# A change to a kernel

A Trainium2 kernel in Tile. Each change is traced through the code before it is run; then its result is given, and at the end why.

## The inputs

From the reference program:

~~~python
D_MODEL = 1024
BATCH = 1
SEQ = 1024
DEPTH = 1
PLE_DIM = 256
D_MIX = D_MODEL
RET_HEADS = 4
RET_HEAD_DIM = 128
RET_WIDTH = RET_HEADS * RET_HEAD_DIM
RET_CHUNK = 128
MLA_HEADS = 8
MLA_NOPE_DIM = 64
MLA_ROPE_DIM = 32
MLA_QK_DIM = MLA_NOPE_DIM + MLA_ROPE_DIM
MLA_V_DIM = 64
MLA_WIDTH = MLA_HEADS * MLA_V_DIM
MLA_Q_LORA = 384
MLA_KV_LORA = 256
Q_BLOCK = 128
IN_COLS = 4 * RET_WIDTH + MLA_Q_LORA + MLA_KV_LORA + MLA_ROPE_DIM
D_FF = ((8 * D_MODEL // 3 + 255) // 256) * 256
ROPE_BASE = 10000.0
EPS = 1e-6
kernel_name = "hybrid_retention_mla_parallel_heads"
_drawn_inputs = setup_inputs
def setup_inputs(seed: int = 0) -> dict:
    key = jax.random.key(seed)
    ks = jax.random.split(key, 24)
    L = DEPTH
    def nrm(k, shape, fan_in):
        return jax.random.normal(k, shape, jnp.float32) * (fan_in ** -0.5)
    def gain(k, shape):
        return 1.0 + 0.05 * jax.random.normal(k, shape, jnp.float32)
    return {
        "x": jax.random.normal(ks[0], (BATCH, SEQ, D_MODEL), jnp.float32),
        "p": jax.random.normal(ks[1], (DEPTH, BATCH, SEQ, PLE_DIM), jnp.float32),
        "positions": jnp.broadcast_to(jnp.arange(SEQ, dtype=jnp.int32)[None], (BATCH, SEQ)),
        "pre_mix_norm": gain(ks[2], (L, D_MODEL)),
        "w_in": nrm(ks[3], (L, D_MODEL, IN_COLS), D_MODEL),
        "ret_gn_w": gain(ks[4], (L, RET_WIDTH)),
        "mla_q_norm": gain(ks[5], (L, MLA_Q_LORA)),
        "w_uq": nrm(ks[6], (L, MLA_Q_LORA, MLA_HEADS * MLA_QK_DIM), MLA_Q_LORA),
        "mla_kv_norm": gain(ks[7], (L, MLA_KV_LORA)),
        "w_ukv": nrm(ks[8], (L, MLA_KV_LORA, MLA_HEADS * (MLA_NOPE_DIM + MLA_V_DIM)), MLA_KV_LORA),
        "w_o": nrm(ks[9], (L, D_MIX, D_MODEL), D_MIX),
        "post_mix_norm": gain(ks[10], (L, D_MODEL)),
        "pre_ffn_norm": gain(ks[11], (L, D_MODEL)),
        "w_gate": nrm(ks[12], (L, D_MODEL, D_FF), D_MODEL),
        "w_up": nrm(ks[13], (L, D_MODEL, D_FF), D_MODEL),
        "w_down": nrm(ks[14], (L, D_FF, D_MODEL), D_FF),
        "post_ffn_norm": gain(ks[15], (L, D_MODEL)),
        "w_ple_proj": nrm(ks[16], (L, PLE_DIM, D_MODEL), PLE_DIM),
        "ple_norm": gain(ks[17], (L, D_MODEL)),
        "w_ple_gate": nrm(ks[18], (L, D_MODEL, D_MODEL), D_MODEL),
        "b_ple_gate": 0.02 * jax.random.normal(ks[19], (L, D_MODEL), jnp.float32),
    }
def setup_inputs(seed=0):
    import zlib
    import numpy as np
    out = dict(_drawn_inputs(seed))
    spreads = {}
    factors = {'mla_q_norm': 6.877,
     'mla_kv_norm': 4.89,
     'ple_norm': 3.624,
     'b_ple_gate': 8.0,
     'ret_gn_w': 8.0}
    for name, (base, spread) in spreads.items():
        noise = np.random.default_rng([zlib.crc32(name.encode()), seed]).standard_normal(out[name].shape)
        drawn = base * np.exp(spread * noise) if base else spread * noise
        out[name] = __import__('jax').numpy.asarray(drawn.astype(out[name].dtype))
    for name, factor in factors.items():
        out[name] = (out[name] * factor).astype(out[name].dtype)
    return out
~~~

## The kernel

This version passes the check below. Parts that the changes do not touch are left out, as marked.

~~~python
import math
from contextlib import ExitStack
import numpy as np
import concourse.bass as bass
import concourse.tile as tile
from concourse import mybir
from concourse._compat import with_exitstack
F32 = mybir.dt.float32
F32R = mybir.dt.float32r
I32 = mybir.dt.int32
BF16 = mybir.dt.bfloat16
AF = mybir.ActivationFunctionType
ALU = mybir.AluOpType
PSUM = bass.MemoryType.PSUM
DRAM = bass.MemoryType.DRAM
P = 128
S = 1024
D = 1024
NT = S // P
EPS = 1e-6
RH, RD = 4, 128
NH, NOPE, ROPE, VD = 8, 64, 32, 64
QK = NOPE + ROPE
QL, KVL = 384, 256
AW = QL + KVL + ROPE
AC = AW // 2
DFF = 2816
NF = DFF // P
NQ = NF // 2
NSLOT = 8
AB = 3
PLE = 256
SC = 1.0 / math.sqrt(QK)
PACK = {"ident": P, "inv_m": ROPE // 2, "w_qn": 3, "w_kvn": 2, "inv_r": 1, "w_gn": RH, "xi": RH, "zeta": RH, "decay": RH}
def _f32(v):
    return float(np.float32(v))
def _pieces(v, bits, n):
    out = []
    for _ in range(n - 1):
        e = math.floor(math.log2(abs(v)))
        q = 2.0 ** (e - bits + 1)
        out.append(math.floor(v / q) * q)
        v -= out[-1]
    return out + [_f32(v)]
TWO_PI = _pieces(2.0 * math.pi, 11, 3)
MAGIC = 1.5 * 2.0**23
MAGIC_HI = MAGIC * 4096.0
PI_LO = float(np.nextafter(np.float32(math.pi), np.float32(0)))
@with_exitstack
def hybrid_layer(ctx: ExitStack, tc: tile.TileContext, a: dict, out: bass.AP):
    nc = tc.nc
    act, dve, pool, pe, sp = nc.scalar, nc.vector, nc.gpsimd, nc.tensor, nc.sync
    const = ctx.enter_context(tc.tile_pool(name="const", bufs=1))
    small = ctx.enter_context(tc.tile_pool(name="small", bufs=4))
    dram = ctx.enter_context(tc.tile_pool(name="dram", bufs=1, space=DRAM))
    ps = ctx.enter_context(tc.tile_pool(name="ps", bufs=2, space=PSUM))
    psf = ctx.enter_context(tc.tile_pool(name="psf", bufs=1, space=PSUM))
    def ps2(name):
        return ps.tile([P, 2 * 512], F32, tag="s", name=name)
    def ps1(name, tag="t"):
        return (ps if tag == "t" else psf).tile([P, 512], F32, tag=tag, name=name)
    def split(hi, lo, src, scale=None, sub=dve):
        if scale is None:
            act.copy(out=hi, in_=src)
            sub.tensor_tensor(out=lo, in0=src, in1=hi.bitcast(F32), op=ALU.subtract)
        else:
            act.activation(hi, src, AF.Copy, scale=scale)
            dve.scalar_tensor_tensor(
                out=lo, in0=src, scalar=scale, in1=hi.bitcast(F32), op0=ALU.mult, op1=ALU.subtract
            )
    def products(dst, terms):
        n = 3 * len(terms)
        m = 0
        for wh, wl, xh, xl in terms:
            for l, r in ((wh, xh), (wh, xl), (wl, xh)):
                pe.matmul(dst, l, r, start=(m == 0), stop=(m == n - 1))
                m += 1
    def pair(name):
        return (ring.tile([P, S], F32R, tag="hi", name=f"hi_{name}"), ring.tile([P, S], F32R, tag="lo", name=f"lo_{name}"))
    def slot(src, n=S, name="w", sub=dve, stage=None, hl=None):
        raw = (raws.tile([P, S], F32, tag="raw", name=f"raw_{name}") if stage is None else stage)[:, :n]
        sp.dma_start(out=raw if len(src.shape) == 2 else raw.rearrange("p (b n) -> p b n", b=src.shape[1]), in_=src)
        hi, lo = pair(name) if hl is None else hl
        split(hi[:, :n], lo[:, :n], raw, sub=sub)
        return hi[:, :n], lo[:, :n]
    def scoped(stack, name, bufs=1, **kw):
        return stack.enter_context(tc.tile_pool(name=name, bufs=bufs, reuse_waits="tile", **kw))
    def rsqrt(dst, src, scale):
        dve.tensor_scalar(out=dst, in0=src, scalar1=scale, scalar2=EPS, op0=ALU.mult, op1=ALU.add)
        n = dst.shape[-1]
        pool.tensor_tensor(out=dst, in0=dst, in1=mhalf[:, :n], op=ALU.pow)
    def bcast(stack_pool, src, name):
        t = stack_pool.tile([P, D], F32, name=name, bufs=1)
        sp.dma_start(out=t, in_=src.broadcast_to([P, D]))
        return t
    pack = const.tile([P, sum(PACK.values())], F32, name="pack")
    mhalf = const.tile([P, 32], F32, name="mhalf")
    pool.memset(mhalf, -0.5)
    views, off = {}, 0
    for name, n in PACK.items():
        views[name] = pack[:, off : off + n]
        off += n
    ident, inv, wq, wkv, invr, gnw, xi, zeta, decay = views.values()
    kd = [dram.tile([NH * NOPE, S], F32, name=f"kd{i}") for i in range(2)]
    qd = [dram.tile([NH * NOPE, S], F32, name=f"qd{i}") for i in range(2)]
    qrd = [dram.tile([NH * ROPE, S], F32, name=f"qrd{i}") for i in range(2)]
    krd = [dram.tile([ROPE, S], F32, name=f"krd{i}") for i in range(2)]
    vd = dram.tile([NH, P, NT, 2 * VD], F32, name="vd")
    md = dram.tile([RH, P, S], F32, name="md")
    hd = [dram.tile([P, D], F32, name=f"hd{t}") for t in range(NT)]
    ed = [dram.tile([P, D], F32, name=f"ed{t}") for t in range(NT)]
    od = [dram.tile([P, D], F32, name=f"od{t}") for t in range(NT)]
    mo = [dram.tile([P, S], F32, name=f"mo{k}") for k in range(4)]
    ld = [dram.tile([7, P, 512], F32, name=f"ld{q}") for q in range(NQ)]
    td = [dram.tile([4, P, 512], F32, name=f"td{q}") for q in range(NQ)]
    st1 = ExitStack()
    st_b = ExitStack()
    big0 = scoped(st1, "big0")
    big1 = scoped(st_b, "big1", side="right")
    bh, bl = [[(big0, big1)[c].tile([P, 4, S], F32R, name=f"{n}{c}") for c in range(2)] for n in ("bh", "bl")]
    def bx(k, cs):
        return bh[k // 4][:, k % 4, cs], bl[k // 4][:, k % 4, cs]
    raws = scoped(st1, "raws", 4)
    ring = scoped(st1, "ring", NSLOT)
    st2 = ExitStack()
    pv = scoped(st2, "pv")
    wpre = pv.tile([P, S], F32, tag="cmask", name="wpre")
    stk = ExitStack()
# ... lines 129 to 134 left out
    cq = pa.tile([P, NT, AW], F32, name="cq")
    def to_features(src, t, tags, bh, bl):
        ts = slice(t * P, (t + 1) * P)
        for c in range(2):
            pt = ps1("ptf", tags[c])
            for i in range(4):
                k = 4 * c + i
                pe.transpose(pt[:, i * P : (i + 1) * P], src[:, k * P : (k + 1) * P], ident)
            v = pt.rearrange("p (k n) -> p k n", k=4)
            split(bh[c][:, :, ts], bl[c][:, :, ts], v)
    def load_in(t):
        xt = pa.tile([P, D], F32, name="xt", bufs=2)
        sp.dma_start(out=xt, in_=a["x"][t * P : (t + 1) * P])
        return xt
    def norm_in(t, xt):
        ss = small.tile([P, 1], F32, name="ss")
        act.activation(cq[:, t, :512].bitcast(BF16), xt, AF.Square, accum_out=ss)
        rsqrt(ss, ss, 1.0 / D)
        dve.scalar_tensor_tensor(out=xt, in0=xt, scalar=ss, in1=wpre, op0=ALU.mult, op1=ALU.mult)
        to_features(xt, t, "tt", bh, bl)
    krt = tb.tile([P, NT, ROPE], F32, name="krt")
    xt = load_in(0)
    sp.dma_start(out=wpre, in_=a["w_pre"].broadcast_to([P, D]))
    sp.dma_start(out=pack, in_=a["pack"])
    norm_in(0, xt)
    wa = []
    for i in range(0, 16, AB):
        m = min(AB, 16 - i)
        stage = tabs.tile([P, S], F32, tag=["tcos", "tsin"][i // AB - 4], name=f"raw_a{i}") if i // AB >= 4 else None
# ... lines 164 to 166 left out
    def wa_of(n, k, c):
        i = 2 * k + c
        return wa[i // AB][n][:, (i % AB) * AC : (i % AB + 1) * AC]
# ... lines 170 to 183 left out
    for t in range(NT):
# ... lines 185 to 188 left out
        pt = ps2(f"pa{t}")
        ca, cb = pt[:, 0:AC], pt[:, 512 : 512 + AC]
        for c, dst in ((0, ca), (1, cb)):
# ... lines 192 to 198 left out
        sst = small.tile([P, 3], F32, name="sst")
        dst = cq[:, t, :]
# ... lines 201 to 205 left out
        fac = small.tile([P, 2], F32, name="fac")
# ... lines 207 to 211 left out
        act.copy(out=krt[:, t, :], in_=cb[:, QL - AC + KVL : AC])
    RA, HR = RD // 2, ROPE // 2
    posi = tb.tile([P, NT], I32, name="posi")
    sp.dma_start(out=posi, in_=a["pos"])
    posf = tb.tile([P, NT], F32, name="posf")
    dve.tensor_copy(out=posf, in_=posi)
    angm, sin, cos = [tb.tile([P, NT, HR], F32, name=n) for n in ("angm", "msin", "mcos")]
# ... lines 219 to 225 left out
    mc = tb.tile([P, NT, ROPE], F32, name="mc")
    ms = tb.tile([P, NT, ROPE], F32, name="ms")
# ... lines 228 to 231 left out
    kr = tb.tile([P, NT, ROPE], F32, name="kr")
    kr2 = tb.tile([P, NT, ROPE], F32, name="kr2")
# ... lines 234 to 239 left out
    for hf in range(2):
# ... lines 241 to 250 left out
    def stage():
        stages.append([pq0, pq][len(stages) % 2])
        return [stages[-1].tile([P, S], F32R, name=n) for n in ("sth", "stl")]
    def store(dst, hl, rows):
        for d, s in zip(dst, hl):
            sp.dma_start(out=d, in_=s[:rows].bitcast(F32))
    hl = stage()
    pt = ps2("pkr")
# ... lines 259 to 263 left out
        pt = ps2(f"pk{j}")
        for hf in range(2):
# ... lines 266 to 272 left out
    def gate_early(h, tag):
        w = slot(a["w_rqkg"][h, 2], name=f"r{h}2")
        early[h] = pv.tile([P, S], F32, tag=tag, name=f"g{h}")
        for hf in range(2):
            cs = slice(hf * 512, (hf + 1) * 512)
            pt = ps1("pge")
            products(pt, [(w[0][:, k * P : (k + 1) * P], w[1][:, k * P : (k + 1) * P], *bx(k, cs)) for k in range(8)])
            act.copy(out=early[h][:, cs], in_=pt)
    gate_early(0, "va")
    for t in range(NT):
        pt = ps1("pv", "of"[t % 2])
        ts = slice(t * P, (t + 1) * P)
        products(pt, [(ct[3 + k][0][:, ts], ct[3 + k][1][:, ts], wkvs[k][0][:, 512:], wkvs[k][1][:, 512:]) for k in range(2)])
        vs = pq.tile([P, NH, 2 * VD], F32R, name="vs", bufs=2)
        split(vs[:, :, :VD], vs[:, :, VD:], pt.rearrange("p (h d) -> p h d", h=NH))
        sp.dma_start(out=vd[:, :, t, :].rearrange("h p d -> p h d"), in_=vs.bitcast(F32))
    wqs = [slot(a["w_uq"][k], 768, name=f"q{k}") for k in range(3)]
    for j in range(NH // 2):
        pt = ps2(f"pq{j}")
        for hf in range(2):
# ... lines 293 to 299 left out
    qr = pq.tile([P, NT, NH * ROPE], F32, name="qr")
    for u in range(NT // 2):
        pt = ps1("pqr", "of"[u % 2])
# ... lines 303 to 307 left out
        q2 = pq.tile([P, 2, NH * ROPE], F32, name="q2", bufs=2)
# ... lines 309 to 321 left out
        pt = ps2("pqt")
# ... lines 323 to 327 left out
    posb = raws.tile([P, S], I32, tag="raw", name="posb")[:, :H2]
    for i in range(2):
        sp.dma_start(out=posb[i * RA : (i + 1) * RA], in_=a["pos_row"][:, i * H2 : (i + 1) * H2].broadcast_to([RA, H2]))
    scr = [raws.tile([P, S], F32, tag="raw", name=f"scr{i}") for i in range(2)]
# ... lines 332 to 336 left out
    tcos, tsin = [tabs.tile([P, S], F32, tag=n, name=n) for n in ("tcos", "tsin")]
    for i in range(2):
        hs, cs = slice(i * RA, (i + 1) * RA), slice(i * H2, (i + 1) * H2)
        for dst, top, bot in ((tcos, rcos, rcos), (tsin, rsin, nsin)):
            sp.dma_start(out=dst[:RA, cs], in_=top[hs])
            sp.dma_start(out=dst[RA:, cs], in_=bot[hs])
    st_a.close()
    pr = scoped(stk, "pr", 2)
    tri = pr.tile([P, P], F32, name="tri", bufs=1)
    sp.dma_start(out=tri, in_=a["tri"])
    g_ret = [1.0 - 2.0 ** (-5.0 - h) for h in range(RH)]
    pending = None
    for j in range(RH // 2):
        wv = [slot(a["w_rv"][j, c], name=f"v{j}{c}") for c in range(2)]
        vt = pr.tile([P, NT, 2 * RD], F32, name="vt", bufs=1)
        for u in range(NT // 2):
            pt = ps1("prv", "of"[u % 2])
            for i in range(2):
                t = 2 * u + i
                ts = slice(t * P, (t + 1) * P)
                products(pt[:, i * 256 : (i + 1) * 256],
                         [(*bx(k, ts),
                           wv[k // 4][0][:, (k % 4) * 256 : (k % 4 + 1) * 256],
                           wv[k // 4][1][:, (k % 4) * 256 : (k % 4 + 1) * 256]) for k in range(8)])
# ... lines 361 to 363 left out
        for hh in range(2):
            h = 2 * j + hh
            wk = [slot(a["w_rqkg"][h, n], name=f"r{h}{n}") for n in range(2 if h in early else 3)]
            def proj(n, hf, dst):
                cs = slice(hf * 512, (hf + 1) * 512)
                products(dst, [(wk[n][0][:, k * P : (k + 1) * P], wk[n][1][:, k * P : (k + 1) * P],
                                *bx(k, cs)) for k in range(8)])
            rprev = None
            for hf in range(2):
# ... lines 373 to 376 left out
                qk = pr.tile([P, S], F32, name="qk")
                t2 = pr.tile([P, S], F32, name="rt", bufs=1)
                def v(ap, rows=slice(0, P)):
                    return ap[rows].rearrange("p (a n) -> p a n", a=2)
                def tab(ap, rows=slice(0, P)):
                    return ap[rows, cs].unsqueeze(1).broadcast_to([rows.stop - rows.start, 2, 512])
                top, bot = slice(0, 64), slice(64, P)
# ... lines 384 to 393 left out
                sg = pr.tile([P, 512], F32, name="sg")
# ... lines 395 to 399 left out
                sT = pr.tile([P, 4, P], F32, name="sT")
# ... lines 401 to 406 left out
                kz = pr.tile([P, 512], F32, name="kz")
# ... lines 408 to 413 left out
                for c in range(4):
# ... lines 415 to 417 left out
                    rn = pr.tile([P, P], F32, name="rn", bufs=7)
# ... lines 419 to 425 left out
                def finish(h=h, hh=hh, hf=hf, vt=vt, qT=qT, sT=sT, rs=rs, sg=sg):
# ... lines 427 to 433 left out
                    st = small.tile([P, 4, 6], F32, name="gst")
                    mv = small.tile([P, 4, 2], F32, name="gmv")
# ... lines 436 to 440 left out
                    f = small.tile([P, 4], F32, name="gf")
# ... lines 442 to 445 left out
                    gn = pr.tile([P, 512], F32, name="gn")
                    for c in range(4):
                        c1 = slice(c * P, (c + 1) * P)
                        dve.tensor_scalar(out=gn[:, c1], in0=py[:, c1], scalar1=mv[:, c, 0:1], scalar2=f[:, c : c + 1],
                                          op0=ALU.subtract, op1=ALU.mult)
                    pgt = ps1("pgt")
                    for c in range(4):
                        c1 = slice(c * P, (c + 1) * P)
                        pe.transpose(pgt[:, c1], gn[:, c1], ident)
                    dve.scalar_tensor_tensor(out=gn, in0=pgt, scalar=gnw[:, h : h + 1], in1=sg, op0=ALU.mult, op1=ALU.mult)
                    sp.dma_start(out=md[h][:, cs], in_=gn)
# ... lines 457 to 459 left out
        pending()
        pending = None
    va = pv.tile([P, NT, 2 * VD], F32R, tag="va", name="va")
    cmask = pv.tile([P, S], F32, tag="cmask", name="cmask")
    sp.dma_start(out=cmask, in_=a["cmask"])
    stk.close()
    def operand(nope, rope, h, nm):
        hl = pair(nm)
        for i in range(2):
            sp.dma_start(out=hl[i][:NOPE].bitcast(F32), in_=nope[i][h * NOPE : (h + 1) * NOPE])
            sp.dma_start(out=hl[i][NOPE:QK].bitcast(F32), in_=rope[i])
        return [t[:QK] for t in hl]
    def heads(h):
        return operand(kd, krd, h, f"k{h}") + operand(qd, [r[h * ROPE : (h + 1) * ROPE] for r in qrd], h, f"q{h}")
    first = heads(0)
    def product_to(dst, lhs, rhs, copy):
        for t in range(NT):
            ts = slice(t * P, (t + 1) * P)
            e = raws.tile([P, S], F32, tag="raw", name="fill")
            for c in range(2):
                cs = slice(c * 512, (c + 1) * 512)
                pt = ps1("fill", (yield))
                products(pt, [(l[0][:, ts], l[1][:, ts], r[0][:, cs], r[1][:, cs]) for l, r in zip(lhs, rhs)])
                copy(out=e[:, cs], in_=pt)
            sp.dma_start(out=dst[t], in_=e)
    def advance(gen, tag, n):
        for _ in range(n):
            try:
                gen.send(tag)
            except StopIteration:
                return
    wp = [slot(a["w_pp"][k], name=f"pp{k}") for k in range(2)]
    pt_ = [slot(a["pT"][k], name=f"pt{k}") for k in range(2)]
    gen = product_to(ed, pt_, wp, act.copy)
# ... lines 494 to 499 left out
    for h in range(NH):
        kh_, kl_, qh, ql = heads(h) if h else first
        if h == 2:
            for k in range(RH):
                raw = raws.tile([P, S], F32, tag="raw", name=f"mr{k}")
# ... lines 505 to 511 left out
        if h == 1:
            vb = pm.tile([P, NT, 2 * VD], F32R, name="vb", bufs=1)
        vt = va if h % 2 == 0 else vb
        sp.dma_start(out=vt.bitcast(F32), in_=vd[h])
        for gg in range(2):
            cs = slice(gg * 512, (gg + 1) * 512)
            po = ps1("po", "of"[gg] if h >= 3 else "o")
            for g in (2 * gg, 2 * gg + 1):
                pb = []
                sc = ps2("sc") if g < 2 else None
                for i in (2 * g, 2 * g + 1):
# ... lines 523 to 534 left out
                    nm = small.tile([P, 1], F32, name="nm")
# ... lines 536 to 538 left out
                    pr_ = pm.tile([P, S], F32, name="pr", bufs=5)
                    rs = small.tile([P, 1], F32, name="rs")
                    act.activation(pr_[:, :n].rearrange("p (c n) -> p c n", c=nc_), sv, AF.Exp, bias=nm, scale=-1.0,
                                   accum_out=rs)
                    ri = small.tile([P, 1], F32, name="ri")
# ... lines 544 to 547 left out
                for jj in range(g + 1):
# ... lines 549 to 552 left out
                    for m, (kk, qq) in enumerate(blk):
                        pe.transpose(pt[:, m * P : (m + 1) * P], pb[qq][:, kk * P : (kk + 1) * P], ident)
                    nn = len(blk) * P
                    th = pm.tile([P, 512], F32R, name="th", bufs=4)[:, :nn]
                    tl = pm.tile([P, 512], F32R, name="tl", bufs=4)[:, :nn]
                    split(th, tl, pt[:, :nn])
                    off = (g % 2) * 256
                    for kk in (2 * jj, 2 * jj + 1):
                        if kk < last:
                            src, dst = slice((kk % 2) * 256, (kk % 2) * 256 + 256), slice(off, off + 256)
                        else:
                            src, dst = slice(256, 384), slice(off + 128, off + 256)
                        pe.matmul(po[:, dst], vt[:, kk, :], th[:, src], start=(kk == 0), stop=False)
                        pe.matmul(po[:, dst], vt[:, kk, :], tl[:, src], start=False, stop=(kk == last))
            if h >= 2:
                advance(gen, "fo"[gg], (2, 1)[gg])
            os_ = pm.tile([P, 512], F32, name="os")
            rows = slice((h % 2) * 64, (h % 2) * 64 + 64)
            act.copy(out=os_[rows], in_=po[64:])
            dve.tensor_tensor(out=os_[rows], in0=po[:64], in1=os_[rows], op=ALU.add)
            sp.dma_start(out=mo[h // 2][rows, cs], in_=os_[rows])
        if h == 4:
            wo2 = [slot(a["w_o"][4 + k], name=f"o{4 + k}", hl=(bh[1][:, k, :], bl[1][:, k, :])) for k in range(4)]
    act.activation(small.tile([P, 1], F32, name="warm", bufs=1), rs, AF.Silu)
    advance(gen, "f", 2 * NT)
    st2.close()
    st3.close()
    st1.close()
    HALF = 512
    B11, B21, B22, T1, T2, T3, T4 = range(7)
    st_x = ExitStack()
    px = scoped(st_x, "px")
    xh, xl = [px.tile([P, 7, 4, HALF], F32R, name=n) for n in ("xh", "xl")]
    graw = scoped(st_x, "graw", 2)
    st3 = ExitStack()
    p3 = scoped(st3, "p3", 2)
    wpm = bcast(p3, a["w_post"], "wpm")
    wpf = bcast(p3, a["w_pref"], "wpf")
    def combos(t1, t2, t3, t4, b11, b12, b21, b22, eng):
        eng.tensor_tensor(out=t1, in0=b12, in1=b11, op=ALU.subtract)
        eng.tensor_tensor(out=t2, in0=b22, in1=t1, op=ALU.subtract)
        eng.tensor_tensor(out=t3, in0=b22, in1=b12, op=ALU.subtract)
        eng.tensor_tensor(out=t4, in0=b21, in1=t2, op=ALU.subtract)
    nblk = 0
    def to_operand(i, j, src):
        nonlocal nblk
        pt = ps1("ptx", "tfto"[nblk % 4])
        nblk += 1
        for k in range(4):
            pe.transpose(pt[:, k * P : (k + 1) * P], src[:, k * P : (k + 1) * P], ident)
        js = slice(j * P, (j + 1) * P)
        split(xh[:, i, :, js], xl[:, i, :, js], pt.rearrange("p (k n) -> p k n", k=4))
    even = None
    for t in range(NT):
        ts = slice(t * P, (t + 1) * P)
        mix, ht = [p3.tile([P, D], F32, name=n, bufs=3) for n in ("mix", "ht")]
        mt = p3.tile([P, 4, P], F32, name="mt", bufs=1)
        mh, ml = [p3.tile([P, 4, P], F32R, name=n) for n in ("mh", "ml")]
        for k in range(4):
            sp.dma_start(out=mt[:, k, :], in_=mo[k][:, ts])
        sp.dma_start(out=mix, in_=od[t])
        sp.dma_start(out=ht, in_=a["x"][ts])
        split(mh, ml, mt)
        pt = ps2("po3")
        for c in range(2):
            cs = slice(c * 512, (c + 1) * 512)
            products(pt[:, cs], [(mh[:, k, :], ml[:, k, :], wo2[k][0][:, cs], wo2[k][1][:, cs]) for k in range(4)])
        dve.tensor_tensor(out=mix, in0=pt, in1=mix, op=ALU.add)
        ss = small.tile([P, 1], F32, name="s3")
        act.activation(p3.tile([P, D], BF16, name="junk", bufs=1), mix, AF.Square, accum_out=ss)
        rsqrt(ss, ss, 1.0 / D)
        dve.scalar_tensor_tensor(out=mix, in0=mix, scalar=ss, in1=wpm, op0=ALU.mult, op1=ALU.mult)
        dve.tensor_tensor(out=ht, in0=ht, in1=mix, op=ALU.add)
        sp.dma_start(out=hd[t], in_=ht)
        ss = small.tile([P, 1], F32, name="s3")
        act.activation(p3.tile([P, D], BF16, name="junk", bufs=1), ht, AF.Square, accum_out=ss)
        rsqrt(ss, ss, 1.0 / D)
        dve.scalar_tensor_tensor(out=mix, in0=ht, scalar=ss, in1=wpf, op0=ALU.mult, op1=ALU.mult)
        j = t // 2
        lo_, hi_ = slice(0, HALF), slice(HALF, D)
        if t % 2 == 0:
            even = (mix, ht)
            to_operand(B11, j, mix[:, lo_])
            to_operand(B21, j, mix[:, hi_])
        else:
            e, he = even
            combos(he[:, lo_], he[:, hi_], ht[:, lo_], ht[:, hi_], e[:, lo_], mix[:, lo_], e[:, hi_], mix[:, hi_], pool)
            to_operand(B22, j, mix[:, hi_])
            for i, src in ((T2, he[:, hi_]), (T1, he[:, lo_]), (T3, ht[:, lo_]), (T4, ht[:, hi_])):
                to_operand(i, j, src)
    st_b.close()
    st3.close()
    st_g = ExitStack()
    gs = scoped(st_g, "gs", 3)
    gsl = scoped(st_g, "gsl", 4)
    gev = scoped(st_g, "gev", 1)
    gga = scoped(st_g, "gga", 2)
    def raw_quads(src, name):
        r = graw.tile([P, 4, HALF], F32, tag="w", name=f"raw_{name}")
        sp.dma_start(out=r, in_=src)
        return r
    def sums():
        return gs.tile([P, 3, HALF], F32, tag="s", name="sums")
    def halves(src, n, name):
        hi, lo = [gsl.tile([P, 2, HALF], F32R, tag=h, name=f"{h}_{name}")[:, :n] for h in ("gh", "gl")]
        split(hi, lo, src)
        return [(hi[:, i], lo[:, i]) for i in range(n)]
    def gate_up_weights(name, q):
        r = raw_quads(a[name][q], name)
        s = sums()
        pool.tensor_tensor(out=s[:, 1], in0=r[:, 2], in1=r[:, 3], op=ALU.add)
        pool.tensor_tensor(out=s[:, 0], in0=s[:, 1], in1=r[:, 0], op=ALU.subtract)
        pool.tensor_tensor(out=s[:, 2], in0=r[:, 1], in1=s[:, 0], op=ALU.subtract)
        pool.tensor_tensor(out=r[:, 2], in0=r[:, 0], in1=r[:, 2], op=ALU.subtract)
        yield from halves(r[:, 0:2], 2, name)
        s2, s1 = halves(s[:, 0:2], 2, name)
        yield s2
        yield s1
        s3, a22 = halves(r[:, 2:4], 2, name)
        yield s3
        yield from halves(s[:, 2:3], 1, name)
        yield a22
    ORDER = ((B11, 0), (B21, 1), (T2, 0), (T1, 1), (T3, 0), (B22, 1), (T4, 0))
    def block_products(name, q):
        pt = ps2("gu")
        banks = pt[:, :HALF], pt[:, HALF:]
        fresh = [True, True, False, True, False, False, False]
        for n, (wh, wl) in enumerate(gate_up_weights(name, q)):
            i, b = ORDER[n]
            m = 0
            for k in range(4):
                ks = slice(k * P, (k + 1) * P)
                for l, r in ((wh, xh), (wh, xl), (wl, xh)):
                    pe.matmul(banks[b], l[:, ks], r[:, i, k, :], start=(fresh[n] and m == 0), stop=(m == 11),
                              skip_group_check=True)
                    m += 1
            yield banks[b]
    def blocks(name, q, use):
        s1, u2, s5 = [gev.tile([P, HALF], F32, name=n, bufs=(2 if n == "s1" else 1)) for n in ("s1", "u2", "s5")]
        g = block_products(name, q)
        act.copy(out=s1, in_=next(g))
        dve.tensor_tensor(out=s1, in0=next(g), in1=s1, op=ALU.add)
        use(0, s1)
        act.copy(out=u2, in_=next(g))
        act.copy(out=s5, in_=next(g))
        dve.tensor_tensor(out=s5, in0=next(g), in1=s5, op=ALU.add)
        use(3, s5)
        dve.tensor_tensor(out=u2, in0=next(g), in1=u2, op=ALU.add)
        use(1, u2)
        use(2, next(g))
    KEPT = (0, 2, 1, 3)
    for q in range(NQ):
        ga = gga.tile([P, 4, HALF], F32, name="ga")
        def gate(b, v):
            act.activation(ga[:, KEPT[b]], v, AF.Silu)
        def up(b, v):
            (dve if b == 2 else pool).tensor_tensor(out=ga[:, KEPT[b]], in0=v, in1=ga[:, KEPT[b]], op=ALU.mult)
        blocks("w_gate", q, gate)
        blocks("w_up", q, up)
        s = sums()
        pool.tensor_tensor(out=s[:, 1], in0=ga[:, 2], in1=ga[:, 3], op=ALU.add)
        pool.tensor_tensor(out=s[:, 0], in0=s[:, 1], in1=ga[:, 0], op=ALU.subtract)
        pool.tensor_tensor(out=s[:, 2], in0=ga[:, 1], in1=s[:, 0], op=ALU.subtract)
        pool.tensor_tensor(out=ga[:, 2], in0=ga[:, 0], in1=ga[:, 2], op=ALU.subtract)
        sp.dma_start(out=ld[q][0:4].rearrange("i p n -> p i n"), in_=ga)
        sp.dma_start(out=ld[q][4:7].rearrange("i p n -> p i n"), in_=s)
        r = raw_quads(a["w_down"][q], "d")
        s = sums()
        combos(s[:, 0], s[:, 1], r[:, 1], r[:, 2], r[:, 0], r[:, 1], r[:, 2], r[:, 3], pool)
        sp.dma_start(out=td[q][0:2].rearrange("i p n -> p i n"), in_=s[:, 0:2])
        sp.dma_start(out=td[q][2:4].rearrange("i p n -> p i n"), in_=r[:, 1:3])
    st_g.close()
    st_x.close()
    st5 = ExitStack()
    pacc = scoped(st5, "pacc")
    acc = [pacc.tile([P, D], F32, name=f"acc{t}") for t in range(NT)]
    ph = scoped(st5, "ph")
    gh, gl = [[ph.tile([P, 4, S], F32R, name=f"{n}{c}") for c in range(2)] for n in ("h2h", "h2l")]
    wpo = bcast(ph, a["w_postf"], "wpo")
    wpl = bcast(ph, a["w_plen"], "wpl")
    bg = bcast(ph, a["b_pg"], "bg")
    draw = scoped(st5, "draw", 5)
    dring = scoped(st5, "dring", 9)
    def dslot(srcs, name, sub=dve):
        n = len(srcs)
        raw = draw.tile([P, D], F32, tag="raw", name=f"raw_{name}")
        for i, src in enumerate(srcs):
            sp.dma_start(out=raw[:, i * (D // n) : (i + 1) * (D // n)] if n > 1 else raw[:, : src.shape[-1]], in_=src)
        m = sum(src.shape[-1] for src in srcs)
        hi, lo = [dring.tile([P, D], F32R, tag=h, name=f"{h}_{name}")[:, :m] for h in ("dh", "dl")]
        split(hi, lo, raw[:, :m], sub=sub)
        return hi, lo
    def wd_quad(i):
        return lambda q: a["w_down"][q][:, i, :]
    def td_quad(i):
        return lambda q: td[q][i]
    bank_b = [ps1("db", n) for n in "ttfo"]
    bank_a2 = [ps2("da") for _ in range(2)]
    bank_a = [bank_a2[j // 2][:, (j % 2) * HALF : (j % 2 + 1) * HALF] for j in range(4)]
    def down(li, rhs, banks, fresh):
        for c in range(0, NQ, 2):
            qs = range(c, min(c + 2, NQ))
            lh, ll = dslot([ld[q][li] for q in qs], "l")
            rh, rl = dslot([rhs(q) for q in qs], "r")
            for n, q in enumerate(qs):
                for j in range(4):
                    ls = slice(n * HALF + j * P, n * HALF + (j + 1) * P)
                    rs_ = slice(n * HALF, (n + 1) * HALF)
                    for m, (l, r) in enumerate(((lh, rh), (lh, rl), (ll, rh))):
                        pe.matmul(banks[j], l[:, ls], r[:, rs_], start=(fresh and q == 0 and m == 0),
                                  stop=(q == NQ - 1 and m == 2), skip_group_check=True)
    def residual(t):
        ts = slice(t * P, (t + 1) * P)
        h1 = draw.tile([P, D], F32, tag="raw", name="h1")
        sp.dma_start(out=h1, in_=hd[t])
        ss = small.tile([P, 1], F32, name="s5")
        act.activation(ph.tile([P, D], BF16, name="junk"), acc[t], AF.Square, accum_out=ss)
        rsqrt(ss, ss, 1.0 / D)
        dve.scalar_tensor_tensor(out=acc[t], in0=acc[t], scalar=ss, in1=wpo, op0=ALU.mult, op1=ALU.mult)
        dve.tensor_tensor(out=acc[t], in0=acc[t], in1=h1, op=ALU.add)
    d1, d2 = slice(0, HALF), slice(HALF, D)
    down(0, wd_quad(0), bank_b, True)
    for j in range(4):
        act.copy(out=acc[2 * j][:, d1], in_=bank_b[j])
    down(1, wd_quad(2), bank_a, True)
    for j in range(4):
        dve.tensor_tensor(out=acc[2 * j][:, d1], in0=bank_a[j], in1=acc[2 * j][:, d1], op=ALU.add)
    down(4, td_quad(1), bank_b, False)
    for j in range(4):
        act.copy(out=acc[2 * j][:, d2], in_=bank_b[j])
    down(5, td_quad(0), bank_a, True)
    for j in range(4):
        act.copy(out=acc[2 * j + 1][:, d2], in_=bank_a[j])
    down(6, wd_quad(3), bank_a, False)
    for j in range(4):
        dve.tensor_tensor(out=acc[2 * j][:, d2], in0=bank_a[j], in1=acc[2 * j][:, d2], op=ALU.add)
    down(2, td_quad(2), bank_b, False)
    for j in range(4):
        dve.tensor_tensor(out=acc[2 * j + 1][:, d2], in0=bank_b[j], in1=acc[2 * j + 1][:, d2], op=ALU.add)
    for j in range(4):
        residual(2 * j)
    def features(t):
        ts = slice(t * P, (t + 1) * P)
        pt = ps2("ptg")
        for k in range(8):
            pe.transpose(pt[:, k * P : (k + 1) * P], acc[t][:, k * P : (k + 1) * P], ident)
        for c in range(2):
            split(gh[c][:, :, ts], gl[c][:, :, ts], pt[:, c * 512 : (c + 1) * 512].rearrange("p (k n) -> p k n", k=4))
    for j in range(4):
        features(2 * j)
    down(3, td_quad(3), bank_b, False)
    for j in range(4):
        act.copy(out=acc[2 * j + 1][:, d1], in_=bank_b[j])
    wg = [dslot([a["w_pg"][k]], f"pg{k}", sub=pool) for k in range(8)]
    order = [0, 2, 4, 6, 1, 3, 5, 7]
    for n, t in enumerate(order):
        ts = slice(t * P, (t + 1) * P)
        if n < 4:
            residual(2 * n + 1)
            features(2 * n + 1)
        et = draw.tile([P, D], F32, tag="raw", name="et")
        sp.dma_start(out=et, in_=ed[t])
        ss = small.tile([P, 1], F32, name="s6")
        act.activation(ph.tile([P, D], BF16, name="junk"), et, AF.Square, accum_out=ss)
        rsqrt(ss, ss, 1.0 / D)
        dve.scalar_tensor_tensor(out=et, in0=et, scalar=ss, in1=wpl, op0=ALU.mult, op1=ALU.mult)
        pt = ps2("pg")
        for c in range(2):
            cs = slice(c * 512, (c + 1) * 512)
            products(pt[:, cs], [(gh[k // 4][:, k % 4, ts], gl[k // 4][:, k % 4, ts], wg[k][0][:, cs], wg[k][1][:, cs]) for k in range(8)])
        z = draw.tile([P, D], F32, tag="raw", name="z")
        for c in range(2):
            cs = slice(c * 512, (c + 1) * 512)
            dve.tensor_tensor(out=z[:, cs], in0=pt[:, cs], in1=bg[:, cs], op=ALU.add)
            act.activation(z[:, cs], z[:, cs], AF.Sigmoid)
            dve.tensor_tensor(out=z[:, cs], in0=z[:, cs], in1=et[:, cs], op=ALU.mult)
# ... lines 829 to 858 left out
    def cols(v, n):
        return c(v.reshape(n, P).T)
    def ff(w):
        return c(w.reshape(2, 4, P, NQ, 2, P).transpose(3, 2, 4, 0, 1, 5)).reshape(NQ, P, 4, 512)
# ... lines 863 to 873 left out
def kernel(**inputs):
# ... lines 875 to 879 left out
    arrays, args = {}, {}
    for name, v in host.items():
        arrays[f"in_{name}"] = v
        args[name] = nc.dram_tensor(f"in_{name}", v.shape, mybir.dt.from_np(v.dtype), kind="ExternalInput").ap()
    out = nc.dram_tensor("out_0", (S, D), F32, kind="ExternalOutput").ap()
# ... lines 885 to 889 left out
~~~

## The check

Each version is built for the chip and then run in the instruction-level simulator with its race detector on. The run must end, and the outputs must be finite and agree with the reference within bounds. A version can fail by a data race, a semaphore race, a deadlock, NaN or inf, wrong values, a read of memory that it has not written, or a refusal by the build. The simulator fills memory that was never written with NaN and refuses most reads of bytes that still belong to an earlier tile. Tile gives a tile its slot at its first write; tiles of one tag take their slots in the order in which the code first writes them, while other ready work may be reordered; a deadlock over slots is found when the kernel is built.

## Change 1, to the kernel above

~~~diff
--- before.py
+++ after.py
@@ -1,3 +1,4 @@
+import collections
 import math
 from contextlib import ExitStack
 import numpy as np
@@ -83,6 +84,11 @@
         hi, lo = pair(name) if hl is None else hl
         split(hi[:, :n], lo[:, :n], raw, sub=sub)
         return hi[:, :n], lo[:, :n]
+    def combos(t1, t2, t3, t4, b11, b12, b21, b22, eng):
+        eng.tensor_tensor(out=t1, in0=b12, in1=b11, op=ALU.subtract)
+        eng.tensor_tensor(out=t2, in0=b22, in1=t1, op=ALU.subtract)
+        eng.tensor_tensor(out=t3, in0=b22, in1=b12, op=ALU.subtract)
+        eng.tensor_tensor(out=t4, in0=b21, in1=t2, op=ALU.subtract)
     def scoped(stack, name, bufs=1, **kw):
         return stack.enter_context(tc.tile_pool(name=name, bufs=bufs, reuse_waits="tile", **kw))
     def rsqrt(dst, src, scale):
@@ -110,7 +116,7 @@
     hd = [dram.tile([P, D], F32, name=f"hd{t}") for t in range(NT)]
     ed = [dram.tile([P, D], F32, name=f"ed{t}") for t in range(NT)]
     od = [dram.tile([P, D], F32, name=f"od{t}") for t in range(NT)]
-    mo = [dram.tile([P, S], F32, name=f"mo{k}") for k in range(4)]
+    mo = [dram.tile([P, 4, P], F32, name=f"mo{t}") for t in range(NT)]
     ld = [dram.tile([7, P, 512], F32, name=f"ld{q}") for q in range(NQ)]
     td = [dram.tile([4, P, 512], F32, name=f"td{q}") for q in range(NQ)]
     st1 = ExitStack()
@@ -344,6 +350,16 @@
     pr = scoped(stk, "pr", 2)
     tri = pr.tile([P, P], F32, name="tri", bufs=1)
     sp.dma_start(out=tri, in_=a["tri"])
+    def down_sums(q):
+        r1, r2, s = [raws.tile([P, S], F32, tag="raw", name=n) for n in ("wd1", "wd2", "wds")]
+        sp.dma_start(out=r1, in_=a["w_down"][q][:, 0:2, :].rearrange("p i n -> p (i n)"))
+        sp.dma_start(out=r2, in_=a["w_down"][q][:, 2:4, :].rearrange("p i n -> p (i n)"))
+        c0, c1 = slice(0, 512), slice(512, S)
+        combos(s[:, c0], s[:, c1], r1[:, c1], r2[:, c0], r1[:, c0], r1[:, c1], r2[:, c0], r2[:, c1], pool)
+        sp.dma_start(out=td[q][0:2].rearrange("i p n -> p i n"), in_=s.rearrange("p (i n) -> p i n", i=2))
+        sp.dma_start(out=td[q][2], in_=r1[:, c1])
+        sp.dma_start(out=td[q][3], in_=r2[:, c0])
+    down_q = 0
     g_ret = [1.0 - 2.0 ** (-5.0 - h) for h in range(RH)]
     pending = None
     for j in range(RH // 2):
@@ -457,6 +473,10 @@
                 if pending is not None:
                     pending()
                 pending = finish
+                for _ in range(1 + (hf and h > 0)):
+                    if down_q < NQ:
+                        down_sums(down_q)
+                        down_q += 1
         pending()
         pending = None
     va = pv.tile([P, NT, 2 * VD], F32R, tag="va", name="va")
@@ -565,12 +585,13 @@
                         pe.matmul(po[:, dst], vt[:, kk, :], th[:, src], start=(kk == 0), stop=False)
                         pe.matmul(po[:, dst], vt[:, kk, :], tl[:, src], start=False, stop=(kk == last))
             if h >= 2:
-                advance(gen, "fo"[gg], (2, 1)[gg])
+                advance(gen, "fo"[gg], (2, 1)[gg] if h < 6 else 1 - gg)
             os_ = pm.tile([P, 512], F32, name="os")
             rows = slice((h % 2) * 64, (h % 2) * 64 + 64)
             act.copy(out=os_[rows], in_=po[64:])
             dve.tensor_tensor(out=os_[rows], in0=po[:64], in1=os_[rows], op=ALU.add)
-            sp.dma_start(out=mo[h // 2][rows, cs], in_=os_[rows])
+            for i in range(4):
+                sp.dma_start(out=mo[4 * gg + i][rows, h // 2, :], in_=os_[rows, i * P : (i + 1) * P])
         if h == 4:
             wo2 = [slot(a["w_o"][4 + k], name=f"o{4 + k}", hl=(bh[1][:, k, :], bl[1][:, k, :])) for k in range(4)]
     act.activation(small.tile([P, 1], F32, name="warm", bufs=1), rs, AF.Silu)
@@ -583,16 +604,10 @@
     st_x = ExitStack()
     px = scoped(st_x, "px")
     xh, xl = [px.tile([P, 7, 4, HALF], F32R, name=n) for n in ("xh", "xl")]
-    graw = scoped(st_x, "graw", 2)
     st3 = ExitStack()
     p3 = scoped(st3, "p3", 2)
     wpm = bcast(p3, a["w_post"], "wpm")
     wpf = bcast(p3, a["w_pref"], "wpf")
-    def combos(t1, t2, t3, t4, b11, b12, b21, b22, eng):
-        eng.tensor_tensor(out=t1, in0=b12, in1=b11, op=ALU.subtract)
-        eng.tensor_tensor(out=t2, in0=b22, in1=t1, op=ALU.subtract)
-        eng.tensor_tensor(out=t3, in0=b22, in1=b12, op=ALU.subtract)
-        eng.tensor_tensor(out=t4, in0=b21, in1=t2, op=ALU.subtract)
     nblk = 0
     def to_operand(i, j, src):
         nonlocal nblk
@@ -602,16 +617,15 @@
             pe.transpose(pt[:, k * P : (k + 1) * P], src[:, k * P : (k + 1) * P], ident)
         js = slice(j * P, (j + 1) * P)
         split(xh[:, i, :, js], xl[:, i, :, js], pt.rearrange("p (k n) -> p k n", k=4))
-    even = None
-    for t in range(NT):
-        ts = slice(t * P, (t + 1) * P)
-        mix, ht = [p3.tile([P, D], F32, name=n, bufs=3) for n in ("mix", "ht")]
-        mt = p3.tile([P, 4, P], F32, name="mt", bufs=1)
+    tiles = {}
+    lo_, hi_ = slice(0, HALF), slice(HALF, D)
+    def project(t):
+        mt = p3.tile([P, 4, P], F32, name="mt")
+        sp.dma_start(out=mt, in_=mo[t])
+        mix, ht = [p3.tile([P, D], F32, name=n, bufs=4) for n in ("mix", "ht")]
+        sp.dma_start(out=mix, in_=od[t])
+        sp.dma_start(out=ht, in_=a["x"][t * P : (t + 1) * P])
         mh, ml = [p3.tile([P, 4, P], F32R, name=n) for n in ("mh", "ml")]
-        for k in range(4):
-            sp.dma_start(out=mt[:, k, :], in_=mo[k][:, ts])
-        sp.dma_start(out=mix, in_=od[t])
-        sp.dma_start(out=ht, in_=a["x"][ts])
         split(mh, ml, mt)
         pt = ps2("po3")
         for c in range(2):
@@ -628,99 +642,118 @@
         act.activation(p3.tile([P, D], BF16, name="junk", bufs=1), ht, AF.Square, accum_out=ss)
         rsqrt(ss, ss, 1.0 / D)
         dve.scalar_tensor_tensor(out=mix, in0=ht, scalar=ss, in1=wpf, op0=ALU.mult, op1=ALU.mult)
+        tiles[t] = (mix, ht)
+    def operands(t):
         j = t // 2
-        lo_, hi_ = slice(0, HALF), slice(HALF, D)
+        mix, ht = tiles[t]
         if t % 2 == 0:
-            even = (mix, ht)
             to_operand(B11, j, mix[:, lo_])
             to_operand(B21, j, mix[:, hi_])
         else:
-            e, he = even
+            e, he = tiles[t - 1]
             combos(he[:, lo_], he[:, hi_], ht[:, lo_], ht[:, hi_], e[:, lo_], mix[:, lo_], e[:, hi_], mix[:, hi_], pool)
             to_operand(B22, j, mix[:, hi_])
             for i, src in ((T2, he[:, hi_]), (T1, he[:, lo_]), (T3, ht[:, lo_]), (T4, ht[:, hi_])):
                 to_operand(i, j, src)
+    for t in range(NT):
+        project(t)
+        if t >= 2:
+            operands(t - 2)
     st_b.close()
+    operands(NT - 2)
+    operands(NT - 1)
     st3.close()
     st_g = ExitStack()
+    graw = scoped(st_g, "graw", 2, side="right")
+    gsl = scoped(st_g, "gsl", 4, side="right")
     gs = scoped(st_g, "gs", 3)
-    gsl = scoped(st_g, "gsl", 4)
     gev = scoped(st_g, "gev", 1)
     gga = scoped(st_g, "gga", 2)
-    def raw_quads(src, name):
-        r = graw.tile([P, 4, HALF], F32, tag="w", name=f"raw_{name}")
-        sp.dma_start(out=r, in_=src)
-        return r
-    def sums():
-        return gs.tile([P, 3, HALF], F32, tag="s", name="sums")
-    def halves(src, n, name):
-        hi, lo = [gsl.tile([P, 2, HALF], F32R, tag=h, name=f"{h}_{name}")[:, :n] for h in ("gh", "gl")]
-        split(hi, lo, src)
-        return [(hi[:, i], lo[:, i]) for i in range(n)]
-    def gate_up_weights(name, q):
-        r = raw_quads(a[name][q], name)
-        s = sums()
+    mats = [(name, q) for q in range(NQ) for name in ("w_gate", "w_up")]
+    raw, sums, parts, bank, part_sums, act_out = {}, {}, {}, {}, {}, {}
+    def load(m):
+        name, q = mats[m]
+        raw[m] = graw.tile([P, 4, HALF], F32, tag="w", name=f"raw_{name}")
+        sp.dma_start(out=raw[m], in_=a[name][q])
+    def weight_sums(m):
+        r = raw[m]
+        s = sums[m] = gs.tile([P, 3, HALF], F32, tag="s", name="sums")
         pool.tensor_tensor(out=s[:, 1], in0=r[:, 2], in1=r[:, 3], op=ALU.add)
         pool.tensor_tensor(out=s[:, 0], in0=s[:, 1], in1=r[:, 0], op=ALU.subtract)
+        pool.tensor_tensor(out=r[:, 2], in0=r[:, 0], in1=r[:, 2], op=ALU.subtract)
         pool.tensor_tensor(out=s[:, 2], in0=r[:, 1], in1=s[:, 0], op=ALU.subtract)
-        pool.tensor_tensor(out=r[:, 2], in0=r[:, 0], in1=r[:, 2], op=ALU.subtract)
-        yield from halves(r[:, 0:2], 2, name)
-        s2, s1 = halves(s[:, 0:2], 2, name)
-        yield s2
-        yield s1
-        s3, a22 = halves(r[:, 2:4], 2, name)
-        yield s3
-        yield from halves(s[:, 2:3], 1, name)
-        yield a22
-    ORDER = ((B11, 0), (B21, 1), (T2, 0), (T1, 1), (T3, 0), (B22, 1), (T4, 0))
-    def block_products(name, q):
-        pt = ps2("gu")
-        banks = pt[:, :HALF], pt[:, HALF:]
-        fresh = [True, True, False, True, False, False, False]
-        for n, (wh, wl) in enumerate(gate_up_weights(name, q)):
-            i, b = ORDER[n]
-            m = 0
-            for k in range(4):
-                ks = slice(k * P, (k + 1) * P)
-                for l, r in ((wh, xh), (wh, xl), (wl, xh)):
-                    pe.matmul(banks[b], l[:, ks], r[:, i, k, :], start=(fresh[n] and m == 0), stop=(m == 11),
-                              skip_group_check=True)
-                    m += 1
-            yield banks[b]
-    def blocks(name, q, use):
-        s1, u2, s5 = [gev.tile([P, HALF], F32, name=n, bufs=(2 if n == "s1" else 1)) for n in ("s1", "u2", "s5")]
-        g = block_products(name, q)
-        act.copy(out=s1, in_=next(g))
-        dve.tensor_tensor(out=s1, in0=next(g), in1=s1, op=ALU.add)
-        use(0, s1)
-        act.copy(out=u2, in_=next(g))
-        act.copy(out=s5, in_=next(g))
-        dve.tensor_tensor(out=s5, in0=next(g), in1=s5, op=ALU.add)
-        use(3, s5)
-        dve.tensor_tensor(out=u2, in0=next(g), in1=u2, op=ALU.add)
-        use(1, u2)
-        use(2, next(g))
+    def weight_part(m, p):
+        src = (raw[m][:, 0:2], sums[m][:, 0:2] if p == 1 else None, raw[m][:, 2:4], sums[m][:, 2:3] if p == 3 else None)[p]
+        n = src.shape[1]
+        hi, lo = [gsl.tile([P, 2, HALF], F32R, tag=h, name=f"{h}_{mats[m][0]}")[:, :n] for h in ("gh", "gl")]
+        split(hi, lo, src)
+        parts[m, p] = hi, lo
+    ORDER = ((B11, 0, 0, 0), (B21, 1, 0, 1), (T2, 0, 1, 0), (T1, 1, 1, 1), (T3, 0, 2, 0), (B22, 1, 3, 0), (T4, 0, 2, 1))
     KEPT = (0, 2, 1, 3)
-    for q in range(NQ):
-        ga = gga.tile([P, 4, HALF], F32, name="ga")
-        def gate(b, v):
-            act.activation(ga[:, KEPT[b]], v, AF.Silu)
-        def up(b, v):
-            (dve if b == 2 else pool).tensor_tensor(out=ga[:, KEPT[b]], in0=v, in1=ga[:, KEPT[b]], op=ALU.mult)
-        blocks("w_gate", q, gate)
-        blocks("w_up", q, up)
-        s = sums()
+    def use(m, b, v):
+        name, q = mats[m]
+        dst = act_out[q][:, KEPT[b]]
+        if name == "w_gate":
+            act.activation(dst, v, AF.Silu)
+        else:
+            dve.tensor_tensor(out=dst, in0=v, in1=dst, op=ALU.mult)
+    def product(m, n):
+        name, q = mats[m]
+        i, b, p, at = ORDER[n]
+        if n == 0:
+            pt = ps2("gu")
+            bank[m] = pt[:, :HALF], pt[:, HALF:]
+            if name == "w_gate":
+                act_out[q] = gga.tile([P, 4, HALF], F32, name="ga")
+        dst = bank[m][b]
+        hi, lo = parts[m, p]
+        x = 0
+        for k in range(4):
+            ks = slice(k * P, (k + 1) * P)
+            for l, r in ((hi, xh), (hi, xl), (lo, xh)):
+                pe.matmul(dst, l[:, at, ks], r[:, i, k, :], start=(n in (0, 1, 3) and x == 0), stop=(x == 11),
+                          skip_group_check=True)
+                x += 1
+        s = part_sums.setdefault(m, {})
+        if n in (0, 2, 3):
+            nm = {0: "s1", 2: "u2", 3: "s5"}[n]
+            s[nm] = gev.tile([P, HALF], F32, name=nm, bufs=(2 if n == 0 else 1))
+            act.copy(out=s[nm], in_=dst)
+        elif n == 6:
+            use(m, 2, dst)
+        else:
+            nm, blk = {1: ("s1", 0), 4: ("s5", 3), 5: ("u2", 1)}[n]
+            dve.tensor_tensor(out=s[nm], in0=dst, in1=s[nm], op=ALU.add)
+            use(m, blk, s[nm])
+    def down_operands(q):
+        ga = act_out[q]
+        s = gs.tile([P, 3, HALF], F32, tag="s", name="dsums")
         pool.tensor_tensor(out=s[:, 1], in0=ga[:, 2], in1=ga[:, 3], op=ALU.add)
         pool.tensor_tensor(out=s[:, 0], in0=s[:, 1], in1=ga[:, 0], op=ALU.subtract)
         pool.tensor_tensor(out=s[:, 2], in0=ga[:, 1], in1=s[:, 0], op=ALU.subtract)
         pool.tensor_tensor(out=ga[:, 2], in0=ga[:, 0], in1=ga[:, 2], op=ALU.subtract)
         sp.dma_start(out=ld[q][0:4].rearrange("i p n -> p i n"), in_=ga)
         sp.dma_start(out=ld[q][4:7].rearrange("i p n -> p i n"), in_=s)
-        r = raw_quads(a["w_down"][q], "d")
-        s = sums()
-        combos(s[:, 0], s[:, 1], r[:, 1], r[:, 2], r[:, 0], r[:, 1], r[:, 2], r[:, 3], pool)
-        sp.dma_start(out=td[q][0:2].rearrange("i p n -> p i n"), in_=s[:, 0:2])
-        sp.dma_start(out=td[q][2:4].rearrange("i p n -> p i n"), in_=r[:, 1:3])
+    nmat = len(mats)
+    steps = [(0, 0), (0, 1), (1, 0), (1, 1)] + [(m, n) for m in (0, 1) for n in range(2, 7)]
+    steps += [(m, n) for m in range(2, nmat) for n in range(7)]
+    at_step = {mn: i for i, mn in enumerate(steps)}
+    todo = collections.defaultdict(list)
+    def when(i, rank, f, *args):
+        todo[max(i, 0)].append((rank, f, args))
+    for m in range(nmat):
+        first = {0: at_step[m, 0], 1: at_step[m, 2], 2: at_step[m, 4], 3: at_step[m, 5]}
+        for p, i in first.items():
+            when(i - 3, 2, weight_part, m, p)
+        when(first[0] - 5, 1, weight_sums, m)
+        when(0 if m < 2 else at_step[m - 2, 4] - 2, 0 if m < 2 else 3, load, m)
+    for i, (m, n) in enumerate(steps):
+        for _, f, args in sorted(todo[i], key=lambda x: x[0]):
+            f(*args)
+        product(m, n)
+        if m % 2 == 0 and m and n == 1:
+            down_operands(m // 2 - 1)
+    down_operands(NQ - 1)
     st_g.close()
     st_x.close()
     st5 = ExitStack()
@@ -728,11 +761,8 @@
     acc = [pacc.tile([P, D], F32, name=f"acc{t}") for t in range(NT)]
     ph = scoped(st5, "ph")
     gh, gl = [[ph.tile([P, 4, S], F32R, name=f"{n}{c}") for c in range(2)] for n in ("h2h", "h2l")]
-    wpo = bcast(ph, a["w_postf"], "wpo")
-    wpl = bcast(ph, a["w_plen"], "wpl")
-    bg = bcast(ph, a["b_pg"], "bg")
-    draw = scoped(st5, "draw", 5)
-    dring = scoped(st5, "dring", 9)
+    draw = scoped(st5, "draw", 5, side="right")
+    dring = scoped(st5, "dring", 9, side="right")
     def dslot(srcs, name, sub=dve):
         n = len(srcs)
         raw = draw.tile([P, D], F32, tag="raw", name=f"raw_{name}")
@@ -777,6 +807,9 @@
     down(1, wd_quad(2), bank_a, True)
     for j in range(4):
         dve.tensor_tensor(out=acc[2 * j][:, d1], in0=bank_a[j], in1=acc[2 * j][:, d1], op=ALU.add)
+    wpo = bcast(ph, a["w_postf"], "wpo")
+    wpl = bcast(ph, a["w_plen"], "wpl")
+    bg = bcast(ph, a["b_pg"], "bg")
     down(4, td_quad(1), bank_b, False)
     for j in range(4):
         act.copy(out=acc[2 * j][:, d2], in_=bank_b[j])
@@ -804,12 +837,12 @@
     for j in range(4):
         act.copy(out=acc[2 * j + 1][:, d1], in_=bank_b[j])
     wg = [dslot([a["w_pg"][k]], f"pg{k}", sub=pool) for k in range(8)]
-    order = [0, 2, 4, 6, 1, 3, 5, 7]
-    for n, t in enumerate(order):
+    for j in range(4):
+        residual(2 * j + 1)
+    for n, t in enumerate([0, 2, 4, 6, 1, 3, 5, 7]):
         ts = slice(t * P, (t + 1) * P)
-        if n < 4:
-            residual(2 * n + 1)
-            features(2 * n + 1)
+        if n >= 2 and n < 6:
+            features(2 * n - 3)
         et = draw.tile([P, D], F32, tag="raw", name="et")
         sp.dma_start(out=et, in_=ed[t])
         ss = small.tile([P, 1], F32, name="s6")
~~~

### Trace

**Step 1, the hunks.**
- `collections` is imported and `combos` moves up unchanged.
- `mo` becomes eight `[P, 4, P]` DRAM tiles, one per `t`.
- `down_sums(q)` is new: three `raws` tiles of tag `raw`, Pool sums, stores to `td[q]`. It is called in the retention loop under the counter `down_q`.
- `advance` gets fewer sends for `h >= 6`, and the `mo` store becomes four DMAs.
- `graw` leaves `st_x`. The `t` loop splits into `project` and `operands`, with `mix`/`ht` at 4 buffers and `mt` at 2. `st_b` closes before the last two `operands`.
- Gate/up becomes a step schedule over `graw`, `gsl`, `gs`, `gev`, `gga` and PSUM tag `s`. `graw` and `gsl` go right.
- `draw`/`dring` go right, three broadcasts come later, and odd `residual`/`features` move.

**Step 2, `down_sums` count and values.** Is every `q` covered? The call count is `1 + (hf and h > 0)`. Head 0 gives 1+1 and heads 1, 2, 3 give 1+2 each, so 2+9 = 11 = `NQ`. With `b11=r1[c0]`, `b12=r1[c1]`, `b21=r2[c0]`, `b22=r2[c1]`, `t3 = b22 - b12` lands in `r1[:, c1]` after `t1` has read `b12`. `t4 = b21 - t2` lands in `r2[:, c0]`. `td[q][2]` and `td[q][3]` take these two, the quads the old `r[:, 1:3]` stored; `td[q][0:2]` takes `t1, t2`. All Pool operands are F32 in SBUF, so GpSimd may touch them.

**Step 3, `raw` slots in retention.** Three tiles live against four buffers. Call 0 takes r1, r2, s. The next `raw` takes the fourth slot and the one after waits for whichever of r1, r2 and s is released first, after its `td[q]` store. Those stores depend only on the two loads and Pool sums issued before them. A doubled call (h=1, hf=1) walks the same ring. Nothing waits on a later first write. The body of `finish` is partly left out, but its printed lines take no `raw` tile.

**Step 4, `mo`.** The old column `gg*512 + i*128` belongs to `t = 4*gg + i`. The store goes to `mo[4 * gg + i][rows, h // 2, :]`. For h=0, gg=0, i=0 this is mo[0] rows 0..63, block 0; for h=7, gg=1, i=3 it is mo[7] rows 64..127, block 3. Two heads fill 128 rows, four pairs fill four blocks, so every byte is written before `sp.dma_start(out=mt, in_=mo[t])`. A DMA reading what a DMA wrote needs a completion wait, per the Trainium skill's DMA page; both sides name the same DRAM tile, so the tracked dependency supplies it.

**Step 5, the fill generator.** Are all `od` tiles made? One product needs 16 sends. Heads 2..5 give 12 and heads 6, 7 give 1 each, making 14. `advance(gen, "f", 2 * NT)` follows before `st2.close()` and finishes t=7, whose `e` has both halves written before the store. Lines 505 to 511 are left out; if `gen` is replaced there at h=2, these counts apply in full, and the final 16 sends cover any remainder regardless.

**Step 6, `project`/`operands` slots.** The order is P0 P1 P2 O0 P3 O1 P4 O2 P5 O3 P6 O4 P7 O5, then O6 O7. P4 takes tile 0's slot, last used in O1, which is before it. P6 needs tile 2, last used in O3, again before it. P7 needs tile 3, also finished in O3. O1 reads `tiles[0]`, still held. `combos` overwrites `he` after its `hd` store and after its use in P0, and both are recorded readers. `wo2`, in `big1`, has its last reader in P7, before `st_b.close()`; O6 and O7 touch only `p3`, `px`, `ident` and PSUM.

**Step 7, space.** Projection: px 112, big1 32, p3 8+32+4+8+2 = 54, total 198 KiB against 204 before. Gate/up: px 112, gs 18, gev 8, gga 16, right 16+32, total 202, unchanged. The last phase has the same tiles as before. No growth.

**Step 8, the schedule's indices.** Steps: (0,0)=0, (0,1)=1, (1,0)=2, (1,1)=3, (0,2..6)=4..8, (1,2..6)=9..13, then m starts at 14+7(m-2). For m=0, load, sums and part 0 all fall at step 0 with ranks 0, 1, 2; parts 1, 2, 3 fall at 1, 3, 4, ahead of uses at 4, 6, 7. For m=2: load at 4, sums at 9, parts at 11, 13, 15, 16, uses at 14, 16, 18, 19. For m=21 (start 147): load at 135, sums at 142, parts at 144, 146, 148, 149. Each dictionary entry exists before it is read.

**Step 9, slot order.** `graw`: load 2 at step 4 rank 3 needs raw 0, last read by part 2 at step 3. Load 3 at 9 needs part 2 of m=1, at 8. In general load m is at start(m-2)+2 and the reader at +1.
`gsl`, four slots: part (0,3) at 4 needs (0,0), last used at 1. (1,1) at 6 needs (1,0), used at 3. (1,2) at 8 needs (0,1), used at 5. (1,3) at 9 needs (0,3) or (0,2), whichever is released first; their last uses are at steps 7 and 8, both earlier. (2,0) at 11 needs the other of these two, both last used by step 8. In the steady part (3,2) at 22 needs (2,3) or (2,2), finished at 19 and 20.
`gs`, three slots: first writes are s0, s1, s2 (9), d0 (15), s3 (16), s4 (23), d1 (29), s5 (30), s6 (37). s5 follows s3, read out at 23; s6 follows s4, read at 30. No cycle.

**Step 10, `gev`, `gga`, PSUM.** `s1` lives twice at steps 0..3, with two buffers. `u2` of m=0 ends at 7 and the next is written at 9; `s5` ends at 6 and the next starts at 10. ga[2] is first written at step 29, after `down_operands(0)` at 15. PSUM pair m=2 at 14 follows pair 0's last read at 8; pair 3 at 21 follows 13.

**Step 11, values and accumulation bits.** Bank 0 starts at n=0 and adds at 2, 4, 6. Bank 1 starts at 1, restarts at 3, adds at 5: the old `fresh` list. The PSUM page says `first_mm` clears the whole bank's bits; each restart touches only its own 2 KiB bank, and the pending read of n=1 is a recorded reader of it. Parts map B11=r0, B21=r1, T2=s0, T1=s1, T3=new r2, B22=s2, T4=r3, as before. In `weight_sums` the overwrite of `r[:, 2]` comes after s1 reads it, and s2 uses only r1 and s0. Up at step 3 multiplies ga block 0, silu'd at step 1; blocks 3, 1, 2 are ready by 6, 7, 8, before 11, 12, 13. The last `use` has one PSUM and one SBUF input on VectorE, within the one-PSUM-input rule.

**Step 12, `down_operands`.** m=2..20 even give q=0..9, and the last line gives 10. up(q) ended one step before m=2q+2 began, so `ga` is complete.

**Step 13, the tail.** `wpo`, `wpl`, `bg` are written before the first `residual`. Odd residuals follow the `d1` copies. `features(2n-3)` at n=2..5 gives 1, 3, 5, 7, while t=1, 3, 5, 7 are consumed at n=4..7. `order` no longer exists; whether left-out tail lines name it cannot be seen.

**Step 14, weighing.** No fault was found. The riskiest new access is `gsl` part (1,3) over (0,3) or (0,2); it is closed by `when(i - 3, 2, weight_part, m, p)`, which puts it at step 9, after products (0,5) and (0,6). Next is the early `st_b.close()`, closed by P7 coming first. The forecast is a pass.

Verdict before the run: it passes the check (chance of passing: 87 in 100).

### Result

The version passed the check. It also gave the right result on a Trainium2 chip.

## Why change 1 passed

A near version produced NaN or inf:

~~~text
NonfiniteError: td10_135 has 65536 nan elements, 100%
~~~

From that version to this one:

~~~diff
--- before.py
+++ after.py
@@ -474,5 +474,5 @@
                     pending()
                 pending = finish
-                for _ in range(2 if h < 2 and hf else 1):
+                for _ in range(1 + (hf and h > 0)):
                     if down_q < NQ:
                         down_sums(down_q)
~~~

The easiest place to break was the count of `down_sums` calls, since the guard `if down_q < NQ` caps it from above and nothing raises it from below. `NQ` is 11. `for _ in range(1 + (hf and h > 0))` gives 1+1 calls for head 0 and 1+2 for each of heads 1, 2 and 3, so 2+9 = 11, and `td[0]` to `td[10]` are all written.

The near version's `range(2 if h < 2 and hf else 1)` gives 3, 3, 2 and 2, which is 10. Its last call is `down_sums(9)`, and no other printed line writes `td[10]`. The message names `td10_135` with 65536 NaN elements, 100%. That is 128 x 512, one quad of the `[4, P, 512]` tile, as a `td[q][i]` load takes. The load is likely the one in `down(4, td_quad(1), bank_b, False)`, the first to read `td`; the message does not name the line.

The deciding rule is that every DRAM tile read must have been written. The count comes from the code, and the NaN fill of unwritten memory from the check. The old kernel had no such count: it stored `td[q]` inside `for q in range(NQ)`.

The trace in hindsight. The forecast was right. Step 2 decided it: "heads 1, 2, 3 give 1+2 each, so 2+9 = 11" recounts correctly and is exactly the sum the near version misses. The slot walks of steps 6 and 10, the schedule of step 8 and the totals of step 7 recount as written. Step 3 leaned on the partly left-out `finish`, step 5 on the left-out setup of `gen`, and step 13 left the name `order` open; the pass settles these. Step 14 ranked a `gsl` slot as riskiest, while the near version broke at the count of step 2.

To carry over. When a per-block store moves out of its own loop into another loop driven by a counter and an upper guard, add up the calls over all trips and compare the sum with the number of blocks later read.
